# A change to a kernel

A Trainium2 kernel in raw Bass. Each change is traced through the code before it is run; then its result is given, and at the end why.

## The inputs

From the reference program:

~~~python
D_MODEL = 1024
BATCH = 1
SEQ = 512
DEPTH = 2
GLA_HEADS = 4
GLA_DK = 64
GLA_DV = 128
GLA_RANK = 16
GLA_TAU = 16.0
GLA_CHUNK = 64
DIFF_HEADS = 4
DIFF_DH = 64
DIFF_DV = 2 * DIFF_DH
Q_BLOCK = 128
A_QK = GLA_HEADS * GLA_DK
A_V = GLA_HEADS * GLA_DV
B_QK = DIFF_HEADS * 2 * DIFF_DH
B_V = DIFF_HEADS * DIFF_DV
EVEN_IN = 2 * A_QK + 2 * A_V + GLA_RANK + 2 * B_QK + B_V
EVEN_MIX = A_V + B_V
DIL_PATTERNS = ((128, 1), (512, 4), (2048, 16))
DIL_GROUPS = 3
DIL_HEADS = 4
DIL_DH = 128
ODD_IN = DIL_GROUPS * 3 * DIL_HEADS * DIL_DH
ODD_MIX = DIL_HEADS * DIL_DH
D_FF = 2816
CONV_W = 3
EPS = 1e-6
N_EVEN = (DEPTH + 1) // 2
N_ODD = DEPTH // 2
GRID_W = 64
CTX_LEN = 256
HEAD_DIM = 64
ATTN_WIDTH = D_MODEL // 2
N_Q_HEADS = ATTN_WIDTH // HEAD_DIM
N_KV_HEADS = 2
Q_GROUP = N_Q_HEADS // N_KV_HEADS
KV_WIDTH = N_KV_HEADS * HEAD_DIM
ATTN_SCALE = HEAD_DIM ** -0.5
ROPE_THETA = 10000.0
POOL_WINDOWS = (2, 4, 8, 16)
POOL_WIDTH = D_MODEL - ATTN_WIDTH
CHUNK = 128
N_MOD = 9
def setup_inputs(seed=0):
    out = dict(first_inputs(seed))
    for name, value in second_inputs(seed + 1).items():
        if name != "x":
            out[name + "_2"] = value
    return out
def setup_inputs(seed=0):
    import zlib
    import numpy as np
    out = dict(_drawn_inputs(seed))
    spreads = {}
    factors = {'norm_ffn': 2.999,
     'ev_b_a': 2.961,
     'ev_gla_gain': 6.311,
     'ev_dq_gain': 4.566,
     'ev_dk_gain': 4.969,
     'ev_lq1': 6.184,
     'ev_lk1': 8.0,
     'ev_diff_gain': 4.793,
     'od_q_gain': 8.0,
     'od_k_gain': 8.0,
     'ffn_conv_b': 6.192,
     'ctx_2': 8.0,
     'c_ctx_2': 4.253,
     'b_mod_2': 5.589,
     'norm_g_2': 3.245,
     'qk_norm_g_2': 8.0,
     'pool_scale_2': 8.0,
     'v_norm_g_2': 21.575,
     'b_sp_2': 31.081,
     'ev_lq2': 8.0,
     'ev_lk2': 8.0}
    for name, (base, spread) in spreads.items():
        noise = np.random.default_rng([zlib.crc32(name.encode()), seed]).standard_normal(out[name].shape)
        drawn = base * np.exp(spread * noise) if base else spread * noise
        out[name] = __import__('jax').numpy.asarray(drawn.astype(out[name].dtype))
    for name, factor in factors.items():
        out[name] = (out[name] * factor).astype(out[name].dtype)
    return out
~~~

## The kernel

This version passes the check below. Parts that the changes do not touch are left out, as marked.

~~~python
from contextlib import ExitStack
import numpy as np
import concourse.bass as bass
from concourse import mybir
F32 = mybir.dt.float32
F32R = mybir.dt.float32r
U32 = mybir.dt.uint32
ALU = mybir.AluOpType
ACT = mybir.ActivationFunctionType
AX_X = mybir.AxisListType.X
P = 128
D = 1024
DC = D // P
S = 512
TT = S // P
CTX = 256
FF = 2816
FC = FF // P
SLAB = 2048
WPOOL = 512
HW = SLAB // 2
NRANK = 8 * 16
HR = NRANK // 2
GROUPS = [(0, 8), (8, 16), (16, FC)]
EPS = 1e-6
N_MOD = 9
# ... lines 27 to 33 stand in the diff
_n = 0
for _name, _k in [("even_in", 13), ("even_out", 4), ("conv0", 34), ("odd_in0", 9), ("odd_in1", 9), ("odd_out", 4),
                  ("conv1", 34), ("ctx_ffn", 34), ("ffn00", 34), ("a_in", 4), ("ctx_kv", 1), ("a_in2", 1),
                  ("a_out", 4), ("ffn01", 34), ("ffn10", 34), ("c_in", 8), ("c_out", 4), ("ffn11", 34)]:
    PLAN[_name] = (_n, _k)
    _n += _k
NSLAB = _n
NORM_ROUND = {"mix0": None, "cffn0": ("even", 0), "mix1": ("conv0", 2), "cffn1": ("odd", 0), "ctx0": None,
              "m00": ("conv1", 2), "ctx1": ("ctx_ffn", 2), "m01": ("ffn00", 2), "m02": ("a", 0), "m10": ("ffn01", 2),
              "m11": ("ffn10", 2), "m12": ("c", 0)}
NORM = {n: i for i, n in enumerate(NORM_ROUND)}
HALVED = {"cffn0": ("even_out", 0, "conv0"), "mix1": ("conv0", 30, "odd_in0"), "cffn1": ("odd_out", 0, "conv1"),
          "m01": ("ffn00", 30, "a_in"), "m02": ("a_out", 0, "ffn01"), "m10": ("ffn01", 30, "ffn10"),
          "m11": ("ffn10", 30, "c_in"), "m12": ("c_out", 0, "ffn11")}
# ... lines 48 to 52 left out
SHORT = {PLAN["odd_out"][0] + _i: 4 * 256 for _i in range(4)}
for _name in ("conv0", "conv1", "ctx_ffn", "ffn00", "ffn01", "ffn10", "ffn11"):
    for _i in range(30, 34):
        SHORT[PLAN[_name][0] + _i] = 6 * 256
def columns_of(s):
    end = SHORT.get(s, SLAB)
    return (end // 2 if end <= SLAB // 2 else SLAB // 2), end
HS = S // 2
IN_CLASSES = ("mix1",)
def pool_part(s):
    for name, width in (("conv0", WPOOL), ("conv1", WPOOL), ("ctx_ffn", WPOOL // 2)):
        first, count = PLAN[name]
        if first <= s < first + count:
            return width
    return 0
def half_cols(norm, row, a):
    if norm not in IN_CLASSES:
        return row[:, a:a + HS]
    return row.rearrange("p (r n) -> p r n", r=4)[:, :, a // 4:(a + HS) // 4]
def by_class(norm, run):
    return run.rearrange("p (n r) -> p r n", r=4) if norm in IN_CLASSES else run
def class_blocks(norm, run):
    return run.rearrange("p (r n) -> p r n", r=4) if norm in IN_CLASSES else run
PAD_MID = 200
RSTD_SLOT = {n: 1 if n == "m00" else 0 for n in NORM}
TOKENS = {n: CTX if n in ("ctx0", "ctx1") else S for n in NORM}
SUMS = {n: [(c, 0, S) for c in range(4)] + [(c, a, a + HS) for a in (0, HS) for c in range(4, 8)] if n in HALVED
        else [(c, 0, TOKENS[n]) for c in range(8)] for n in NORM}
UNITS = {n: [(c, a, a + HS) for a in range(0, TOKENS[n], HS) for c in range(8)] for n in NORM}
# ... lines 82 to 93 left out
for _name, _k in [("even", 1), ("conv0", 3), ("odd", 1), ("conv1", 3), ("ctx_ffn", 3), ("ffn00", 3), ("a", 1),
                  ("ffn01", 3), ("ffn10", 3), ("c", 1), ("ffn11", 3)]:
# ... lines 96 to 100 left out
SPLIT = {}
_n = 0
for _name, _k in [("mix0", 16), ("even", 8), ("cffn0", 16), ("conv0", FC), ("mix1", 16), ("odd", 4), ("cffn1", 16),
                  ("conv1", FC), ("ctx0", 8), ("ctx_ffn", FC), ("ffn00", FC), ("m01", 16),
                  ("a", 8), ("m02", 16), ("ffn01", FC), ("m10", 16), ("ffn10", FC), ("m11", 16), ("c", 8), ("m12", 16),
                  ("ffn11", FC)]:
    SPLIT[_name] = (_n, _k)
# ... lines 108 to 110 left out
for _name, _k in [("eps", 1), ("norm_mix", 16), ("norm_ffn", 16), ("conv_w", 2 * 3 * 2 * FC), ("conv_b", 2 * 2 * FC),
# ... lines 112 to 121 left out
KA_ROT, KA_COS, KA_SIN, NROT, NA = 0, 128, 640, 1152, 1152 + 2048
NEG = -1e30
SM_MAX, SM_SUM = 8, 12
LN_EXP_SET = 6
LAMBDA_INIT = 0.2
# ... lines 127 to 132 stand in the diff
        self.c0, self.n = first, end - first
        self.k0 = PLAN[name][0] + slab_of_chunk(first)
        self.e = self.k0 + self.n - 1
        self.base = 0
# ... lines 137 to 142 left out
    def hi(self, k, what):
# ... lines 144 to 163 left out
for _name in SEVEN:
    for _a, _b in SEVEN_RUNS:
# ... lines 166 to 172 left out
MOD = {"conv0": (0, 44, 66, (3, 3, 3, 3, 3, 3, 3, 3)), "conv1": (22, 90, 112, (2, 2, 2, 2, 0, 0, 0, 0)),
       "ffn00": (None, None, 120, (3, 3, 1, 0, 3, 3, 1, 0)), "ffn01": (None, None, 134, (2, 2, 1, 0, 2, 2, 1, 0))}
# ... lines 175 to 193 left out
def build(nc, w_rank, stream, mod_stream, c_rows, params, xT, ctxT, keep, k_even, k_odd, k_a, w_a2, pool_w, w_spT, b_sp, out):
    def ts(i, n):
        return bass.ts(i, n)
    with ExitStack() as es:
        def sb(name, shape, dt=F32):
            return es.enter_context(nc.sbuf_tensor(name, shape, dt))
        def sem(name):
            return es.enter_context(nc.semaphore(name))
        def scope(tensors):
            made = []
            with ExitStack() as own:
                for name, shape, *dt in tensors:
                    made.append(own.enter_context(nc.sbuf_tensor(name, shape, dt[0] if dt else F32)))
            return made
        x = sb("x", [P, DC, S])
        h_hi = sb("h_hi", [P, DC, S], F32R)
# ... lines 210 to 213 left out
        stg_r, sq_r = scope([("stg_r", [P, 2, S], F32R), ("sq_r", [P, 2, S], F32R)])
# ... lines 215 to 233 left out
        _, mid_hi, mid_lo, sg, cg, cv = scope([
            ("below_mid", [P, PAD_MID]), ("mid_hi", [P, 2, 8, S], F32R), ("mid_lo", [P, 2, 8, S], F32R), ("sg", [P, 2, S]),
            ("cg", [P, 2, S]), ("cv", [P, 2, S])])
        _, cx = scope([("below_cx", [P, PAD_MID + 38 * S]), ("cx", [P, DC, CTX])])
        res = {S: x, CTX: cx}
        _, mx_hi, mx_lo = scope([("below_mx", [P, PAD_MID + 34 * S]), ("mx_hi", [P, 2, S], F32R), ("mx_lo", [P, 2, S], F32R)])
        _, xhi, _, xlo = scope([("below_xhi", [P, PAD_MID + 8 * S]), ("xhi", [P, 2, SLAB], F32R), ("below_xlo", [P, 8 * S]),
                                ("xlo", [P, 2, SLAB], F32R)])
# ... lines 242 to 248 stand in the diff
        def raw_a2(s):
            return raw[:, s % 2, R_A12:R_A12 + 1024].rearrange("p (b n) -> p b n", b=2)
        h_ctx = mid_lo[:, 1]
        stgh = stg[:].rearrange("p b (h n) -> p (b h) n", n=HS)
        (aq, ak, sag, bq, bk, av, bv, arT, wa2, ke, gt, decay, attm, gb, kk, kkT, gst) = scope([
# ... lines 254 to 257 left out
        _, u_hi, u_lo = scope([("below_u", [P, 4 * S]), ("u_hi", [P, DC, S], F32R), ("u_lo", [P, DC, S], F32R)])
        _, *dtmp = scope([("below", [P, 24 * S + S + 256 + NEVEN + 4 * S + 16 + 2 * S]),
                          ("dP", [P, 2, 2 * S]), ("dW", [P, 2, S]), ("dWT", [P, 2, S])])
        oq, okk, ov, ko, ko_r, oP, oW, oWT, oo = scope([
            ("oq", [P, 6, S]), ("okk", [P, 6, S]), ("ov", [P, 3, TT, 256]), ("ko", [P, NODD]), ("ko_r", [P, NODD], F32R),
            ("oP", [P, 2, 768]), ("oW", [P, 2, 768]), ("oWT", [P, 2, 768]), ("oo", [P, 4, S])])
        near_qlo, _, near_klo, _, _, near_qhi, near_khi = scope([
            ("near_qlo", [P, 2, S], F32R), ("below_klo", [P, 4 * S]), ("near_klo", [P, 2, S], F32R), ("above_klo", [P, 4 * S]),
            ("below_near", [P, 6 * S]), ("near_qhi", [P, 2, S], F32R), ("near_khi", [P, 2, S], F32R)])
        qa, kall, vall, pp, pa, pb, pd, _, ka, wpool, rot, aP, aW, aWT = scope([
# ... lines 268 to 270 left out
        _, q_hi = scope([("below_q_hi", [P, PAD_MID + 38 * S + 24]), ("q_hi", [P, 4, S], F32R)])
        _, k_hi = scope([("below_k_hi", [P, 24 * S + 224]), ("k_hi", [P, CTX + S], F32R)])
        q_lo, k_lo = scope([("q_lo", [P, 4, S], F32R), ("k_lo", [P, CTX + S], F32R)])
        v_rows = aWT[:, 3, :]
        _, krot = scope([("below_krot", [P, 34 * S + 224]), ("krot", [P, NROT])])
        _, hc_hi, hc_lo = scope([("below_hc", [P, 26 * S + 224]), ("hc_hi", [P, DC, CTX], F32R),
                                 ("hc_lo", [P, DC, CTX], F32R)])
        u, vt, wsp, bsp, sv, vss = scope([
# ... lines 279 to 294 left out
        lo_done = sem("lo_done")
# ... lines 296 to 334 left out
        near_hi = sem("near_hi")
        near_lo = sem("near_lo")
        pair_half = sem("pair_half")
        pair_act = sem("pair_act")
# ... lines 339 to 344 stand in the diff
        str_copy = sem("str_copy")
        str_sum = sem("str_sum")
        str_hi = sem("str_hi")
        str_lo = sem("str_lo")
# ... lines 349 to 354 left out
        def att_sems(n):
            return {k: sem(f"{n}_{k}") for k in ("scores", "negmax", "probs", "weights", "turned", "copied", "mixed",
                                                 "taken")}
        def hn_sems(n):
            return {k: sem(f"{n}_{k}") for k in ("sq", "hi", "lo", "stat", "rstd", "out")}
# ... lines 360 to 377 left out
        rope = {k: sem(f"rope_{k}") for k in ("rot", "done", "hi", "lo")}
# ... lines 379 to 385 left out
        def x_ready(e, norm, c, first_half=False):
# ... lines 387 to 397 left out
        ADAPTED = {"ctx0": (0, 0, 1), "ctx1": (1, 24, 1), "m00": (2, 0, 0), "m01": (3, 24, 0), "m02": (4, 48, 0),
                   "m10": (5, 72, 0), "m11": (6, 96, 0), "m12": (7, 120, 0)}
        def norm_scale(norm, c):
            if norm in PLAIN:
                return par[:, PLAIN[norm] + c:PLAIN[norm] + c + 1]
            return modA[:, ADAPTED[norm][0], c:c + 1]
        def norm_shift(norm, c):
            if norm in PLAIN:
# ... lines 406 to 411 stand in the diff
        def rot_bank(i):
            return aux[2 + i % 2][:] if i < 4 else aux[(HN["a"][0] + 4) % 2][:]
        def projections_taken(e, name):
            n = ("even_in", "odd_in0", "odd_in1", "a_in2").index(name) + 1
# ... lines 416 to 421 left out
        def pair_taken(e, s):
            k = PAIRS.index(s) + 1
# ... lines 424 to 427 left out
        def _(sp):
# ... lines 429 to 445 left out
            first = slab_of("conv1", 8)
            loads(2, first)
            sp.wait_ge(stg_ready, SPLIT["conv1"][0] + 1)
            sp.dma_start(cx[:], ctxT.rearrange("(c p) t -> p c t", p=P)).then_inc(ctx_loaded, 16)
            loads(first, NSLAB)
            for c in range(DC):
                sp.wait_ge(x_written, written(("ffn11", 2), c))
# ... lines 453 to 455 left out
        def _(pe):
# ... lines 457 to 475 left out
            def unit_ready(norm, u):
                pe.wait_ge(hi_done, SPLIT[norm][0] + u + 1)
                pe.wait_ge(lo_done, SPLIT[norm][0] + u + 1)
# ... lines 479 to 522 left out
            def slab_out(s, slot, a_hi, a_lo, K, T, js=(0, 1), split0=None, after={}, banks=None):
                slab_split(s)
                for kc in range(K):
                    if split0 is not None:
                        pe.wait_ge(hi_done, split0 + kc + 1)
                        pe.wait_ge(lo_done, split0 + kc + 1)
                    for j in js:
                        o = (banks or acc[slot])[j][:, 0:T]
                        hi, lo = w_tile(whi, slot, kc, j), w_tile(wlo, slot, kc, j)
# ... lines 532 to 630 left out
            def down_slab(s, chunks, split0=None, js=(0, 1)):
                slab_split(s)
                for kc, c in enumerate(chunks):
                    if split0 is not None:
                        pe.wait_ge(hi_done, split0 + c + 1)
                        pe.wait_ge(lo_done, split0 + c + 1)
# ... lines 637 to 641 left out
            def product(at, right_hi, right_lo, o, start, stop):
                for kc in range(4):
                    w = slice(at + kc * P, at + kc * P + P)
                    hi, lo, b_hi, b_lo = fhi[:, w], flo[:, w], right_hi(kc), right_lo(kc)
# ... lines 646 to 654 left out
            def seven_products(run):
# ... lines 656 to 662 left out
                pe.wait_ge(t_lo_done, 4 * (SEVEN.index(run.name) + 1))
# ... lines 664 to 700 left out
            def head_stats(name, tiles, width, T=S):
                for i in tiles:
# ... lines 703 to 710 left out
                    pe.wait_ge(hn["hi"], PARTS[n] + 1)
# ... lines 712 to 717 left out
            def attention(sems, n0, end, scores, nblocks, w_ap, mix, name, last_slab):
# ... lines 719 to 873 left out
            for ps in range(2):
# ... lines 875 to 893 left out
                def odd_mix(n):
                    hh, r = ODD_U[n % 8]
                    if r == 0 and n // 4 >= 2:
                        pe.wait_ge(stg_ready, SPLIT["odd"][0] + n // 4 - 1)
# ... lines 898 to 994 left out
            def a_mix(p):
                j, t = A_U[2 * p]
                if t == 0 and j >= 1:
                    pe.wait_ge(stg_ready, SPLIT["a"][0] + j)
# ... lines 999 to 1021 left out
            pe.wait_ge(stg_ready, SPLIT["a"][0] + 7)
# ... lines 1023 to 1051 left out
        def _(act):
# ... lines 1053 to 1058 left out
            def split_next(s, i2=0, halves=(0, 1)):
                if s + 2 < NSLAB:
                    mid, end = columns_of(s + 2)
# ... lines 1062 to 1065 left out
                    if 1 in halves:
                        A(whi[:, s % 2, mid:end], raw[:, s % 2, mid:end], ACT.Copy).then_inc(whi_done, 1)
            def square(norm, k):
                c, a, b = SUMS[norm][k]
                x_ready(act, norm, c, first_half=(a == 0 and b == HS and norm in HALVED))
# ... lines 1071 to 1087 left out
            def inv_rms(src, tmp, dst):
                link(A(tmp, src, ACT.Ln, bias=par[:, PC["eps"]:PC["eps"] + 1]))
                return A(dst, tmp, ACT.Exp, scale=-0.5)
            def inverse(name, k=0):
                a, b = (0, TOKENS[name]) if name not in HALVED else (k * HS, k * HS + HS)
# ... lines 1093 to 1095 left out
                r = rstd[:, RSTD_SLOT[name], a:b]
                inv_rms(aux[0][:, a:b], r, r).then_inc(rstd_ready, 1)
            def unit_hi(norm, u):
                c, a, b = UNITS[norm][u]
# ... lines 1100 to 1106 stand in the diff
                    A(dst, y, ACT.Copy).then_inc(hi_done, 1)
                else:
                    A(dst, y, ACT.Identity, bias=shift).then_inc(hi_done, 1)
            def halved(norm, then=None):
# ... lines 1111 to 1145 left out
            def head_square(n, src, T=S):
# ... lines 1147 to 1149 left out
                if n in PARTS:
                    act.wait_ge(hn["sq"], n + 1)
                    A(sq_hi(n, T), sq[:, n % 2, 0:T], ACT.Copy).then_inc(hn["hi"], 1)
# ... lines 1153 to 1186 left out
            def ffn(name, kind, T, layer, middle=None, early=None, each=None):
                s0, n0 = slab_of(name), SPLIT[name][0]
                def chunk(s, slot, c, i2, n, dst):
# ... lines 1190 to 1195 left out
                    if kind == "conv":
# ... lines 1197 to 1199 left out
                        A(cg[:, b, 0:T], g, ACT.Identity, scale=par[:, bass.ds(wc + 2 * 2 * FC + c + i2, 1)],
                          bias=par[:, bass.ds(bc + c + i2, 1)]).then_inc(center_done, 1)
                        A(cv[:, b, 0:T], v, ACT.Identity, scale=par[:, bass.ds(wc + 2 * 2 * FC + FC + c + i2, 1)],
                          bias=par[:, bass.ds(bc + FC + c + i2, 1)]).then_inc(center_done, 1)
# ... lines 1204 to 1265 left out
            def run_second(run):
# ... lines 1267 to 1272 left out
                act.wait_ge(t_lo_done, 4 * (SEVEN.index(run.name) + 1))
                take_a(run, k)
            def take_a(run, k):
# ... lines 1276 to 1278 left out
                A(copy_a, acc[k % 2][0][:, 0:HS], ACT.Copy).then_inc(str_copy, 1)
# ... lines 1280 to 1286 left out
            def ffn_seven(name, middle=None, late=None):
                s0, n0 = slab_of(name), SPLIT[name][0]
                runs = [r for r in RUNS if r.name == name]
                def silu_table():
                    A(small[:, 63:64], par[:, PC["eps"]:PC["eps"] + 1], ACT.Silu)
# ... lines 1292 to 1300 stand in the diff
                    act.wait_ge(stg_ready, n - 1)
# ... lines 1302 to 1308 stand in the diff
                    c = run.chunk(k)
                    n, last = n0 + c, k == run.e
                    if not last:
                        act.wait_ge(str_prod, run.product(k, "Q1"))
                        act.wait_ge(raw_loaded[(k + 1) % 2], 16 * ((k + 1) // 2 + 1))
                        A(fhi[:, W_A21:W_A21 + 512], raw[:, (k + 1) % 2, R_A21:R_A21 + 512], ACT.Copy).then_inc(str_hi, 1)
                    act.wait_ge(str_prod, run.product(k, "Q7"))
                    if run.base or k > run.k0:
                        act.wait_ge(str_block, run.block(k - 1, "C12") if k > run.k0 else 3 * run.base)
                    A(copy_r3, acc[k % 2][1][:, 0:HS], ACT.Copy).then_inc(str_copy, 1)
# ... lines 1319 to 1323 left out
                    A(copy_b, acc[k % 2][0][:, 0:HS], ACT.Copy).then_inc(str_copy, 1)
# ... lines 1325 to 1329 left out
                    else:
                        mid, end = columns_of(k + 1)
# ... lines 1332 to 1334 left out
                        A(whi[:, (k + 1) % 2, mid:end], raw[:, (k + 1) % 2, mid:end], ACT.Copy).then_inc(whi_done, 1)
                    act.wait_ge(str_block, run.block(k, "C21"))
                    act.wait_ge(stg_ready, n - 1)
                    A(sg[:, n % 2, 0:HS], c21, ACT.Silu).then_inc(str_silu, 1)
# ... lines 1339 to 1343 left out
                    A(sg[:, n % 2, HS:], acc[k % 2][0][:, 0:HS], ACT.Silu).then_inc(silu_done, 1)
                    if not last:
                        act.wait_ge(wlo_pool_done, k + 2)
                        A(fhi[:, W_W:W_W + 512], zw[:, 1], ACT.Copy).then_inc(whi_done, 1)
                    else:
                        next_split(k)
# ... lines 1350 to 1355 stand in the diff
                        middle()
                        silu_table()
                for r, run in enumerate(runs):
                    for k in run.slabs():
# ... lines 1360 to 1378 left out
            def attention(sems, n0, end, width, ncomp, p_ap, wt_ap, last_slab, after=None, only_first=False,
                          first=True):
                def expo(n):
# ... lines 1382 to 1386 left out
                    for c in range(ncomp):
                        w = width(n)
                        last = A(p_ap[:, b, c * S:c * S + w], scores[:, c * S:c * S + w], ACT.Exp,
                                 bias=small[:, SM_MAX + 2 * b + c:SM_MAX + 2 * b + c + 1],
# ... lines 1391 to 1447 left out
            def gla_pair(p):
# ... lines 1449 to 1453 left out
                A(kk[:, p, :], gt[:, 1, :], ACT.Ln, bias=ones[:, 0:1]).then_inc(gla["abs"], 1)
# ... lines 1455 to 1461 left out
            def pair_out(s, dst0, dst2):
                act.wait_ge(pair_half, PAIRS.index(s) + 1)
# ... lines 1464 to 1522 left out
            for ps in range(2):
# ... lines 1524 to 1548 left out
                def odd_hi(j):
                    act.wait_ge(stg_ready, SPLIT["odd"][0] + j + 1)
# ... lines 1551 to 1554 left out
                attention(sem_odd, 8 * ps, 8 * ps + 8, lambda n: 768, 1, oP, oWT, slab_of(nm, 8), odd_units,
                          first=False)
# ... lines 1557 to 1608 left out
            for i in range(2):
                act.wait_ge(rope["done"], i + 1)
                A(q_hi[:, i, :], qa[:, i, :], ACT.Copy).then_inc(rope["hi"], 1)
            take("a_in", 3, pp[:, 0, 8:8 + S])
            head_inverse(HN["a"][0] + 4)
            for i in range(2, 4):
                act.wait_ge(rope["done"], i + 1)
                A(q_hi[:, i, :], qa[:, i, :], ACT.Copy).then_inc(rope["hi"], 1)
# ... lines 1617 to 1625 left out
            A(k_hi[:, CTX:], kall[:, CTX:], ACT.Copy).then_inc(rope["hi"], 1)
            act.wait_ge(hn["out"], HN["ctx"][0] + 1)
            A(k_hi[:, 0:CTX], kall[:, 0:CTX], ACT.Copy).then_inc(rope["hi"], 1)
# ... lines 1629 to 1677 left out
            for i in range(2):
                s = slab_of("c_in", 2 + 2 * i)
                split_next(s)
                for t in range(TT):
                    if t == 0:
                        act.wait_ge(pair_half, PAIRS.index(s) + 1)
# ... lines 1684 to 1703 left out
            def c_hi(j):
                act.wait_ge(stg_ready, SPLIT["c"][0] + j + 1)
# ... lines 1706 to 1718 left out
        def _(dve):
# ... lines 1720 to 1725 left out
            def split_next(s, i2=0, halves=(0, 1)):
                if s + 2 < NSLAB:
                    mid, end = columns_of(s + 2)
                    if 0 in halves and pool_part(s) < mid:
                        dve.wait_ge(whi_half, s + 1 + i2)
                        dve.wait_ge(slab_done, s + 1 + i2)
                        w = slice(pool_part(s), mid)
# ... lines 1733 to 1741 left out
                    w = slice(mid, end)
                    V.tensor_tensor(wlo[:, s % 2, w], raw[:, s % 2, w], whi[:, s % 2, w].bitcast(F32),
                                    ALU.subtract).then_inc(wlo_done, 1)
            def stg_free(n):
                if n >= 2:
                    dve.wait_ge(hi_done, n - 1)
                    dve.wait_ge(lo_done, n - 1)
# ... lines 1749 to 1756 left out
            def add_square(norm, k):
# ... lines 1758 to 1761 left out
                V.tensor_tensor(ss[:, a:b], ss[:, a:b], sq[:, k % 2, a:b], ALU.add).then_inc(sum_done, 1)
            def unit_y(norm, u):
                c, a, b = UNITS[norm][u]
                n = SPLIT[norm][0]
# ... lines 1766 to 1782 stand in the diff
                if shift is None:
                    V.tensor_tensor(dst, y, hi, ALU.subtract).then_inc(lo_done, 1)
                else:
                    V.scalar_tensor_tensor(out=dst, in0=y, scalar=shift, in1=hi, op0=ALU.add, op1=ALU.subtract)\
                        .then_inc(lo_done, 1)
            def units(norm):
                cnt = len(UNITS[norm])
# ... lines 1790 to 1794 left out
            def residual_half(s, r, gate, first_half, order):
# ... lines 1796 to 1799 left out
                a = 0 if first_half else HS
                for j in range(2):
# ... lines 1802 to 1804 left out
                    ps = acc[s % 2][j][:, 0:HS] if first_half else aux[s - slab_of(*HALVED_AT[r])][:, j * HS:j * HS + HS]
                    y = x[:, c, a:a + HS]
                    if gate is None:
                        ins = V.tensor_tensor(y, ps, y, ALU.add)
                    else:
                        ins = V.scalar_tensor_tensor(out=y, in0=ps, scalar=gates[:, gate, c:c + 1], in1=y, op0=ALU.mult,
                                                     op1=ALU.add)
                    ins.then_inc(x_written, 1)
            def halved(norm, gate):
                r, s0 = NORM_ROUND[norm], slab_of(*HALVED[norm][:2])
                halves = 2 * list(HALVED).index(norm)
# ... lines 1816 to 1871 left out
            def sum_xy(run, k):
                r = raw[:, k % 2]
                dve.wait_ge(raw_loaded[k % 2], 16 * (k // 2 + 1))
                V.tensor_tensor(xy, r[:, R_A11:R_A11 + 512].unsqueeze(1).to_broadcast([P, 2, 512]), r.rearrange("p (b n) -> p b n", b=2)[:, :, R_A12:R_A12 + 512],
                                ALU.add).then_inc(str_sum, 1)
            def sum_z(run, k):
                dve.wait_ge(str_sum, run.sums(k, "XY"))
                V.tensor_tensor(zw[:, 0], xy[:, 0], raw[:, k % 2, R_A21:R_A21 + 512], ALU.add).then_inc(str_sum, 1)
            def sum_w(run, k):
                dve.wait_ge(str_sum, run.sums(k, "Z"))
                V.tensor_tensor(zw[:, 1], zw[:, 0], raw[:, k % 2, R_A22:R_A22 + 512], ALU.add).then_inc(wlo_pool_done, 1)
            def run_first(run):
# ... lines 1884 to 1886 left out
                dve.wait_ge(t_lo_done, 4 * (SEVEN.index(run.name) + 1))
                sum_xy(run, k)
                dve.wait_ge(str_hi, run.hi(k, "A21"))
# ... lines 1890 to 1893 left out
                dve.wait_ge(str_hi, run.hi(k, "Z"))
# ... lines 1895 to 1899 left out
            def run_second(run):
                k = run.k0
                dve.wait_ge(str_hi, run.hi(k, "XY"))
# ... lines 1903 to 1910 left out
                elif s + 1 in RUN_AT:
                    run_second(RUN_AT[s + 1])
                else:
                    split_next(s)
# ... lines 1915 to 1921 stand in the diff
                    ins.then_inc(t_summed, 1)
# ... lines 1923 to 1929 stand in the diff
                    t_step(V.tensor_tensor(t(0), t(0), h(h_lo, 0, 0), ALU.add))
                    dve.wait_ge(t_summed, done[0])
                    t_step(V.tensor_tensor(t(0), t(0), h(h_lo, 0, 1), ALU.subtract))
                    t_step(V.tensor_tensor(t(2), h(h_hi, 0, 1), h(h_hi, 1, 1), ALU.subtract))
                    dve.wait_ge(t_summed, done[0])
                    t_step(V.tensor_tensor(t(2), t(2), h(h_lo, 0, 1), ALU.add))
                    dve.wait_ge(t_summed, done[0])
                    t_step(V.tensor_tensor(t(2), t(2), h(h_lo, 1, 1), ALU.subtract))
                def t_second():
                    dve.wait_ge(t_summed, t0 + 3)
                    t_step(V.scalar_tensor_tensor(out=t(1), in0=t(0), scalar=-1.0, in1=h(h_hi, 1, 1), op0=ALU.mult,
                                                  op1=ALU.subtract))
                    dve.wait_ge(t_summed, done[0])
                    t_step(V.tensor_tensor(t(1), t(1), h(h_lo, 1, 1), ALU.subtract))
                    dve.wait_ge(t_summed, done[0])
# ... lines 1945 to 1954 stand in the diff
                    dve.wait_ge(lo_done, n - 1)
                def normal(c):
                    s, n = s0 + slab_of_chunk(c), n0 + c
                    dve.wait_ge(silu_done, SILU_CH[name] + c + 1)
                    free(n)
# ... lines 1960 to 1971 stand in the diff
                    V.tensor_tensor(mid_of(c)[1], stg[:, (n0 + c) % 2, :], mid_of(c)[0].bitcast(F32), ALU.subtract)\
                        .then_inc(lo_done, 1)
                def seven(run, k):
                    c = run.chunk(k)
# ... lines 1976 to 1978 left out
                    if not last:
                        sum_xy(run, k + 1)
                        dve.wait_ge(str_hi, run.hi(k + 1, "A21"))
# ... lines 1982 to 1989 left out
                    V.tensor_tensor(c21, aux[k % 2][:, 0:HS], copy_a, ALU.add).then_inc(str_block, 1)
                    dve.wait_ge(str_prod, run.product(k, "Q5"))
                    dve.wait_ge(str_copy, run.copy(k, "R3"))
                    V.tensor_tensor(c12, copy_r3, bank[0][:, 0:HS], ALU.subtract).then_inc(str_block, 1)
                    if not last:
                        dve.wait_ge(str_hi, run.hi(k + 1, "XY"))
                        w_low_two(W_X, xy).then_inc(str_lo, 1)
                        dve.wait_ge(str_hi, run.hi(k + 1, "Z"))
# ... lines 1998 to 2003 left out
                    V.tensor_tensor(c11, bank[1][:, 0:HS], copy_b, ALU.subtract).then_inc(str_block, 1)
                    dve.wait_ge(str_silu, run.base + k - run.k0 + 1)
                    dve.wait_ge(str_block, run.block(k, "C11"))
                    free(n)
                    V.tensor_tensor(stg[:, n % 2, 0:HS], sg[:, n % 2, 0:HS], c11, ALU.mult)
# ... lines 2009 to 2012 left out
                    V.tensor_tensor(stg[:, n % 2, HS:], sg[:, n % 2, HS:], c12, ALU.mult).then_inc(stg_ready, 1)
                    if not last:
                        dve.wait_ge(whi_done, k + 2)
                        w_low(W_W, zw[:, 1]).then_inc(str_lo, 1)
# ... lines 2017 to 2022 stand in the diff
                        middle()
                for r, run in enumerate(runs):
                    for k in run.slabs():
                        seven(run, k)
# ... lines 2027 to 2045 left out
            def mod_bias(name):
# ... lines 2047 to 2049 left out
                if up_at is not None:
                    runs += [(up_at, FC, 2), (extra_at, FC, 1)]
                for m0, n, ws in runs:
                    b0 = PC["b_mod"] + m0
                    for w in range(ws):
                        link(V.tensor_tensor(modT[:, m0:m0 + n, w], modT[:, m0:m0 + n, w], par[:, b0:b0 + n], ALU.add))
            adapted = [0]
            def adapt(norms, halves):
                for n, ly, j, w in norms:
                    k = 72 * ly + 8 * (3 * j + 1)
                    g = par[:, PC["norm_g"] + 24 * ly + 8 * j:PC["norm_g"] + 24 * ly + 8 * j + 8]
                    V.scalar_tensor_tensor(out=modA[:, n, :], in0=modT[:, k:k + 8, w], scalar=1.0, in1=g, op0=ALU.add,
# ... lines 2062 to 2068 left out
            def ffn(name, kind, T, layer, gate, middle=None, early=None, each=None):
                s0, n0 = slab_of(name), SPLIT[name][0]
                def chunk(s, slot, c, i2, n):
                    b = n % 2
                    g, v = acc[slot][0], acc[slot][1]
                    if kind == "conv":
                        wc = PC["conv_w"] + layer * 3 * 2 * FC
                        k0 = CONV_CH[name] + c
                        for h, (buf, ps) in enumerate(((cg, g), (cv, v))):
                            dve.wait_ge(center_done, 2 * k0 + h + 1 + 2 * i2)
                            for tap, sh in ((1, 1), (0, 2)):
                                if sh == 2:
                                    dve.wait_ge(tap_done, 4 * k0 + 2 * h + 1 + 4 * i2)
                                V.scalar_tensor_tensor(
                                    out=buf[:, b, sh:T], in0=ps[:, 0:T - sh],
                                    scalar=par[:, bass.ds(wc + tap * 2 * FC + h * FC + c + i2, 1)],
                                    in1=buf[:, b, sh:T], op0=ALU.mult, op1=ALU.add).then_inc(tap_done, 1)
# ... lines 2086 to 2099 left out
                    dve.wait_ge(lo_done, n - 1 + i2)
# ... lines 2101 to 2143 left out
            def square_lo(name, i, T=S):
                n = HN[name][0] + i
                dve.wait_ge(hn["hi"], PARTS[n] + 1)
# ... lines 2147 to 2160 left out
            def attention(sems, n0, end, ncomp, p_ap, w_ap, nblocks, after, last_slab, only_first=False):
# ... lines 2162 to 2297 left out
            def pair_out(s, dst1, dst3):
                dve.wait_ge(pair_half, PAIRS.index(s) + 1)
# ... lines 2300 to 2369 left out
            dve.wait_ge(stg_ready, SPLIT["even"][0] + 4)
# ... lines 2371 to 2377 left out
            def gla_lo(j):
                dve.wait_ge(hi_done, n0 + j + 1)
                V.tensor_tensor(h_lo[:, j, :], sag[:, j, :], h_hi[:, j, :].bitcast(F32), ALU.subtract).then_inc(lo_done, 1)
# ... lines 2381 to 2386 left out
            def free(i):
                stg_free(n0 + 4 + i)
            def diff_lo(j):
                dve.wait_ge(hi_done, n0 + 5 + j)
                V.tensor_tensor(h_lo[:, 4 + j, :], stg[:, (n0 + j) % 2, :], h_hi[:, 4 + j, :].bitcast(F32),
                                ALU.subtract).then_inc(lo_done, 1)
# ... lines 2393 to 2404 left out
            for ps in range(2):
# ... lines 2406 to 2439 left out
                def odd_lo(j):
                    dve.wait_ge(hi_done, SPLIT["odd"][0] + j + 1)
                    V.tensor_tensor(h_lo[:, j, :], oo[:, j, :], h_hi[:, j, :].bitcast(F32), ALU.subtract)\
                        .then_inc(lo_done, 1)
# ... lines 2444 to 2495 left out
            def rotary(i):
# ... lines 2497 to 2502 left out
                V.tensor_tensor(t_, rot[:, 0, :], rot[:, 1, :], ALU.add).then_inc(rope["done"], 1)
            def q_low(i):
                dve.wait_ge(rope["hi"], i + 1)
                V.tensor_tensor(q_lo[:, i, :], qa[:, i, :], q_hi[:, i, :].bitcast(F32), ALU.subtract)\
                    .then_inc(rope["lo"], 1)
            def k_low(at, hi_count):
                dve.wait_ge(rope["hi"], hi_count)
# ... lines 2510 to 2623 left out
            def c_lo(j):
                dve.wait_ge(hi_done, n0 + j + 1)
                V.tensor_tensor(h_lo[:, j, :], u[:, j, :], h_hi[:, j, :].bitcast(F32), ALU.subtract).then_inc(lo_done, 1)
# ... lines 2627 to 2640 left out
        def _(pool):
# ... lines 2642 to 2656 left out
            def split_h(name, T=S, first=0, count=8):
                for c in range(first, first + count):
                    n = SPLIT[name][0] + c
                    pool.wait_ge(hi_done, n + 1)
                    G.tensor_tensor(h_lo[:, c, 0:T], stg[:, n % 2, 0:T], h_hi[:, c, 0:T].bitcast(F32), ALU.subtract)\
                        .then_inc(lo_done, 1)
            def ffn(name, T):
                s0, n0 = slab_of(name), SPLIT[name][0]
                def up(s, c0, cnt, slot_mid):
                    with pool.Fori(0, cnt // 2) as i:
                        for j in range(2):
# ... lines 2668 to 2672 left out
                            G.tensor_tensor(dst,
                                            stg[:, (n0 + c0 + j) % 2, 0:T].unsqueeze(1),
                                            mid_hi[:, slot_mid, bass.ds(2 * i + j, 1), 0:T].bitcast(F32),
                                            ALU.subtract).then_inc(lo_done, 1)
# ... lines 2677 to 2727 left out
def ffn_slabs_seven(up, down):
    (a0, b0), (a1, b1), (a2, b2) = GROUPS
    first = SEVEN_RUNS[0][0]
# ... lines 2731 to 2864 left out
~~~

## The check

Each version is built for the chip and then run in the instruction-level simulator with its race detector on. The run must end, and the outputs must be finite and agree with the reference within bounds. A version can fail by a data race, a semaphore race, a deadlock, NaN or inf, wrong values, a read of memory that it has not written, or a refusal by the build. The simulator fills memory that was never written with NaN and refuses most reads of bytes that still belong to an earlier tile.

## Change 1, to the kernel above

~~~diff
--- before.py
+++ after.py
@@ -27,7 +27,7 @@
 DIL = (1, 4, 16)
 POOL_WINDOWS = (2, 4, 8, 16)
 SEVEN = ('ffn00', 'ffn01', 'ffn10', 'ffn11')
-SEVEN_RUNS = [(6, 10), (10, 18), (18, FC)]
+SEVEN_RUNS = [(4, 10), (10, 18), (18, FC)]
 def slab_of_chunk(c):
     return c if c < 10 else c + 4 if c < 18 else c + 8
 PLAN = {}
@@ -127,6 +127,9 @@
 SILU_CH = {n: FC * i for i, n in enumerate(["conv0", "conv1", "ctx_ffn", "ffn00", "ffn01", "ffn10", "ffn11"])}
 CONV_CH = {"conv0": 0, "conv1": FC}
 NBLOCK = 2 * N_MOD * DC
+WHOLE = {"m02": "ffn01", "m10": "ffn10", "m12": "ffn11"}
+T_BASE = {"ffn00": 0, "ffn01": 10, "ffn10": 14, "ffn11": 18}
+T_COUNT = {n: (3, 8, 6, 10) if n == "ffn00" else (1, 3, 2, 4) for n in T_BASE}
 class Run:
     def __init__(self, name, r, first, end):
         self.name, self.r = name, r
@@ -242,7 +245,8 @@
         t_hi, t_lo = [v[:].rearrange("p e (i n) -> p (e i) n", i=2) for v in (xhi, xlo)]
         fhi, flo = [v[:].rearrange("p s n -> p (s n)") for v in (whi, wlo)]
         _, t_all = scope([("below_t_all", [P, PAD_MID + 24 * S]), ("t_all", [P, 4, 2 * S])])
-        t_sum = [t_all[:, i, :] for i in range(4)]
+        _, h_all = scope([("below_h_all", [P, PAD_MID + 34 * S]), ("h_all", [P, 4, 2 * S])])
+        t_sum = {n: [(t_all if n == "ffn00" else h_all)[:, i, :] for i in range(4)] for n in SEVEN}
         xy, zw = sq[:], rstd[:]
         copy_a, copy_b, copy_r3, c21 = [crow[:, 1, i * HS:i * HS + HS] for i in range(4)]
         c12, c11 = ss[:, 0:HS], ss[:, HS:]
@@ -339,6 +343,7 @@
         pair_dve = sem("pair_dve")
         stored = sem("stored")
         t_summed = sem("t_summed")
+        t_whole = sem("t_whole")
         t_hi_done = sem("t_hi_done")
         t_lo_done = sem("t_lo_done")
         str_prod = sem("str_prod")
@@ -406,6 +411,12 @@
                 return None
             _, k, w = ADAPTED[norm]
             return modT[:, k + c, w:w + 1]
+        def normed(norm, u):
+            c, a, b = UNITS[norm][u]
+            if norm not in WHOLE:
+                return class_blocks(norm, stgh[:, u % 4, :])
+            i = ((0, 2), (3, 1))[c // 4][a // HS]
+            return h_all[:, i, HS * (c % 4):HS * (c % 4) + HS]
         def mid_of(c):
             i = c if c < 10 else c - 8 if c < 16 else c - 16
             return (mid_hi[:, 0, i], mid_lo[:, 0, i]) if i < 8 else (mx_hi[:, i - 8], mx_lo[:, i - 8])
@@ -1100,7 +1111,7 @@
                 n = SPLIT[norm][0] + u
                 act.wait_ge(stg_ready, n + 1)
                 shift = norm_shift(norm, c)
-                dst, y = half_cols(norm, h_hi[:, c, :], a), class_blocks(norm, stgh[:, u % 4, :])
+                dst, y = half_cols(norm, h_hi[:, c, :], a), normed(norm, u)
                 if norm == "ctx0":
                     dst = h_ctx[:, c, 0:CTX]
                 if shift is None:
@@ -1292,9 +1303,14 @@
                 def mid_high(c):
                     act.wait_ge(stg_ready, n0 + c + 1)
                     A(mid_of(c)[0], stg[:, (n0 + c) % 2, :], ACT.Copy).then_inc(hi_done, 1)
+                def whole(norm, c):
+                    act.wait_ge(lo_done, SPLIT[norm][0] + 8 + c + 1)
+                    w = slice(HS * (c % 4), HS * (c % 4) + HS)
+                    y = h_all[:, 0:3:2, w] if c < 4 else h_all[:, 1:4:2, w]
+                    A(y, y, ACT.Identity, bias=norm_shift(norm, c)).then_inc(t_whole, 1)
                 def t_high(i):
-                    act.wait_ge(t_summed, 10 * SEVEN.index(name) + (3, 8, 6, 10)[i])
-                    A(t_hi[:, i, :], t_sum[i], ACT.Copy).then_inc(t_hi_done, 1)
+                    act.wait_ge(t_summed, T_BASE[name] + T_COUNT[name][i])
+                    A(t_hi[:, i, :], t_sum[name][i], ACT.Copy).then_inc(t_hi_done, 1)
                 def normal(c):
                     s, n = s0 + slab_of_chunk(c), n0 + c
                     act.wait_ge(slab_done, s + 1)
@@ -1302,7 +1318,10 @@
                     A(sg[:, n % 2, :], acc[s % 2][0], ACT.Silu).then_inc(silu_done, 1)
                     next_split(s)
                     mid_high(c)
-                    if c == 2:
+                    if c < 2 and name == "ffn00":
+                        t_high(c)
+                        t_high(c + 2)
+                    if c == 1 and name != "ffn00":
                         for i in (0, 2, 1, 3):
                             t_high(i)
                 def seven(run, k):
@@ -1350,6 +1369,10 @@
                         mid_high(c)
                 if middle:
                     silu_table()
+                for norm in WHOLE:
+                    if WHOLE[norm] == name:
+                        for c in range(8):
+                            whole(norm, c)
                 for c in range(runs[0].c0):
                     normal(c)
                     if middle and c == 1:
@@ -1766,17 +1789,17 @@
                 dve.wait_ge(rstd_ready, STAT_AT[norm] + (u // 8 if norm in HALVED else 0) + 1)
                 x_ready(dve, norm, c)
                 free = n - 1 if u < 2 else n if u < 4 else n + u - 3
-                if free > 0:
+                if free > 0 and norm not in WHOLE:
                     dve.wait_ge(hi_done, free)
                     dve.wait_ge(lo_done, free)
-                V.scalar_tensor_tensor(out=class_blocks(norm, stgh[:, u % 4, :]),
+                V.scalar_tensor_tensor(out=normed(norm, u),
                                        in0=by_class(norm, res[TOKENS[norm]][:, c, a:b]), scalar=norm_scale(norm, c),
                                        in1=by_class(norm, rstd[:, RSTD_SLOT[norm], a:b]), op0=ALU.mult, op1=ALU.mult)\
                     .then_inc(stg_ready, 1)
             def unit_lo(norm, u):
                 c, a, b = UNITS[norm][u]
                 dve.wait_ge(hi_done, SPLIT[norm][0] + u + 1)
-                y, hi = class_blocks(norm, stgh[:, u % 4, :]), half_cols(norm, h_hi[:, c, :], a).bitcast(F32)
+                y, hi = normed(norm, u), half_cols(norm, h_hi[:, c, :], a).bitcast(F32)
                 dst, shift = half_cols(norm, h_lo[:, c, :], a), norm_shift(norm, c)
                 if norm == "ctx0":
                     hi, dst = h_ctx[:, c, 0:CTX].bitcast(F32), h_ctx[:, c, CTX:]
@@ -1915,7 +1938,7 @@
             def ffn_seven(name, gate, early=None, middle=None):
                 s0, n0 = slab_of(name), SPLIT[name][0]
                 runs = [r for r in RUNS if r.name == name]
-                t0 = 10 * SEVEN.index(name)
+                t0 = T_BASE[name]
                 done = [t0]
                 def t_step(ins):
                     done[0] += 1
@@ -1923,7 +1946,7 @@
                 def h(buf, row, half):
                     return buf[:, 4 * row:4 * row + 4, half * HS:half * HS + HS].bitcast(F32)
                 def t(i):
-                    return t_sum[i].rearrange("p (c n) -> p c n", n=HS)
+                    return t_sum[name][i].rearrange("p (c n) -> p c n", n=HS)
                 def t_first():
                     t_step(V.tensor_tensor(t(0), h(h_hi, 0, 0), h(h_hi, 0, 1), ALU.subtract))
                     dve.wait_ge(t_summed, done[0])
@@ -1945,10 +1968,20 @@
                     t_step(V.tensor_tensor(t(3), t(1), h(h_hi, 1, 0), ALU.add))
                     dve.wait_ge(t_summed, done[0])
                     t_step(V.tensor_tensor(t(3), t(3), h(h_lo, 1, 0), ALU.add))
-                def t_low():
-                    for j, i in enumerate((0, 2, 1, 3)):
+                def t_whole_first():
+                    dve.wait_ge(t_whole, 8 * list(WHOLE.values()).index(name) + 8)
+                    t_step(V.tensor_tensor(t(0), t(0), t(2), ALU.subtract))
+                    t_step(V.tensor_tensor(t(2), t(2), t(1), ALU.subtract))
+                def t_whole_second():
+                    dve.wait_ge(t_summed, t0 + 2)
+                    t_step(V.scalar_tensor_tensor(out=t(1), in0=t(0), scalar=-1.0, in1=t(1), op0=ALU.mult,
+                                                  op1=ALU.subtract))
+                    dve.wait_ge(t_summed, t0 + 3)
+                    t_step(V.tensor_tensor(t(3), t(1), t(3), ALU.add))
+                def t_low(first, end):
+                    for j, i in list(enumerate((0, 2, 1, 3)))[first:end]:
                         dve.wait_ge(t_hi_done, 4 * SEVEN.index(name) + j + 1)
-                        V.tensor_tensor(t_lo[:, i, :], t_sum[i], t_hi[:, i, :].bitcast(F32), ALU.subtract)\
+                        V.tensor_tensor(t_lo[:, i, :], t_sum[name][i], t_hi[:, i, :].bitcast(F32), ALU.subtract)\
                             .then_inc(t_lo_done, 1)
                 def free(n):
                     dve.wait_ge(hi_done, n - 1)
@@ -1960,12 +1993,16 @@
                     V.tensor_tensor(stg[:, n % 2, :], sg[:, n % 2, :], acc[s % 2][1], ALU.mult).then_inc(stg_ready, 1)
                     next_split(s)
                     mid_low(c)
-                    if c == 1:
-                        t_first()
-                    if c == 2:
+                    if c == 0 and name == "ffn00":
                         t_second()
-                    if c == 3:
-                        t_low()
+                        t_low(0, 2)
+                    if c == 1 and name == "ffn00":
+                        t_low(2, 4)
+                    if c == 0 and name != "ffn00":
+                        t_whole_first()
+                        t_whole_second()
+                    if c == 1 and name != "ffn00":
+                        t_low(0, 4)
                 def mid_low(c):
                     dve.wait_ge(hi_done, n0 + c + 1)
                     dve.wait_ge(lo_done, n0 + c)
@@ -2017,6 +2054,8 @@
                     else:
                         next_split(k)
                         mid_low(c)
+                if name == "ffn00":
+                    t_first()
                 for c in range(runs[0].c0):
                     normal(c)
                     if middle and c == 1:
~~~

### Trace

1. The diff, in order.
   - `SEVEN_RUNS` starts at chunk 4 instead of 6.
   - New tables are `WHOLE`, `T_BASE` and `T_COUNT`.
   - `h_all` is [P,4,1024] F32 at `PAD_MID + 34*S`. `t_sum` becomes a dict: `t_all` for ffn00, `h_all` for the rest.
   - New semaphore `t_whole`.
   - `normed()` picks the buffer for the normalised value. `unit_hi`, `unit_y` and `unit_lo` use it.
   - ACT gets `whole` and new `t_high` counts and places.
   - `unit_y` drops the `free` waits for m02, m10 and m12.
   - DVE runs `t_first` ahead of the loop for ffn00, adds `t_whole_first` and `t_whole_second`, and slices `t_low`.

2. Memory of `h_all`, in units of S=512 words after `PAD_MID`. `mid_hi` is 0-16, `mid_lo` 16-32, `sg` 32-34, `cg` 34-36, `cv` 36-38. `mx_hi` is 34-36, `mx_lo` 36-38 and `cx` 38-42. `h_all` covers 34-42, ending exactly where `cx` ends, so this scope does not go above `cx`.

3. Does `h_all` destroy live `cx`? ffn00 keeps `t_all` at 24-32, so `cx` stays intact through ffn00. The first `h_all` write is in m02, after a_out starts. By then `q_hi` at `38*S + 24` has already been laid over `cx`. `q_hi` feeds the attention that produces a_out's input, and `unit_y` comes after `rstd_ready` and `x_ready`, thus after a_out products. The visible tenants are dead.

4. Do `mx_hi` and `mx_lo` collide with it? `mid_of(8)` and `mid_of(9)` use them. Group (8,16) is reduced in slabs 22 to 25, since `slab_of_chunk(18)` is 26. m10 starts at slab 30 of ffn01, after those reads. In the new round chunk 8 is stored long after `t_low(0, 4)` at chunk 1. ACT's `mid_high(8)` follows a `stg_ready` increment that DVE issues after `t_low`. No overlap in time there.

5. `normed` indices. With c<4, a=0 gives 0 and a=HS gives 2; with c>=4, a=0 gives 3 and a=HS gives 1. `whole` takes `h_all[:, 0:3:2, w]` (0,2) for c<4 and `h_all[:, 1:4:2, w]` (1,3) otherwise, shape [P,2,256]. Both token halves of chunk c receive the shift once. In and out are the same F32 SBUF elements, a legal activation.

6. Is `whole` ordered with `unit_lo`, which still needs the unshifted y? The units run c=0..7 for half 0 and then for half 1. `whole` waits `lo_done` at `SPLIT[norm][0] + 8 + c + 1`, which is unit 8+c; unit c is earlier. Each `unit_lo` waits its `hi_done`, so the ACT read is covered as well. Closed for c=0, 4 and 7 alike.

7. Dropped waits. The `free` pair guarded the four `stgh` quarters. For WHOLE norms, sixteen units go to sixteen distinct 256-word pieces: 16*256 = 4096 words = 8S. Nothing is reused within the norm. ffn01's `normal(0)` still writes `stg` only after `free(n)`. `lo_done` ordering still has all of the prior splits behind it, because the x being normalised came from products that consumed them.

8. Algebra. The old code made t0=h00-h01, t2=h01-h11, t1=-t0-h11 and t3=t1+h10. The new initial contents are t0=h00, t2=h01, t1=h11, t3=h10. `t(0)-t(2)`, `t(2)-t(1)`, `-t(0)-t(1)` and `t(1)+t(3)` give the same four sums. Their order is right: t1 is consumed by t2 before t1 changes.

9. DVE hazards among these. Operation 1 reads t2 and operation 2 overwrites it with no wait. This is write after read, not read after write. The Trainium skill on the Vector engine says the next operation starts only after the pipe empties; its warning concerns data written and then read, and it does not say that an overwrite may go without a wait. Operation 2 does not read t0. Operation 3 waits `t0 + 2`, covering t0 and the earlier t1 read; operation 4 waits `t0 + 3`.

10. Counts. ffn00 makes ten steps: t0 at 3, t2 at 6, t1 at 8, t3 at 10, matching (3,8,6,10). The others make four: t0 at 1, t2 at 2, t1 at 3, t3 at 4, matching (1,3,2,4). Bases 0, 10, 14, 18 are cumulative. `t_whole` waits are 8, 16, 24, with eight increments per round.

11. ffn00, first trips. DVE: `t_first` (steps 1-6), then `normal(0)`, whose `mid_low` needs ACT's `mid_high(0)`. ACT does that before `t_high(0)` and `t_high(2)`, which wait 3 and 6, already issued by DVE. DVE then runs `t_second` to step 10 and `t_low(0, 2)`, waiting `t_hi_done` 1 and 2 for t0 and t2. In chunk 1 ACT produces t1 and t3, and DVE waits 3 and 4. No cycle.

12. `t_lo` sits at 24-32, the same bytes as `t_all`. `t_low(0, 2)` therefore replaces t0 and t2 in place. t0's last sum reader was step 7, and `t_second` has waited past it. ACT's copies are covered by `t_hi_done`. t1 and t3 are untouched until `t_low(2, 4)`.

13. Is `t_first` too early? Its `h_lo` operands come only after a wait on its own first step, which follows the earlier DVE work. Its target is `mid_lo[:, 1]`, also `h_ctx`. If the last ctx_ffn residual precedes it, every PE read is over. The m00 placement and the use of `early` are left out, so this order is unseen.

14. Other rounds. ACT runs `whole` before `normal(0)`, and DVE waits for it inside `normal(0)` after `mid_low(0)`. ACT needs nothing later from DVE for `whole`. `t_high` for all four comes after `mid_high(1)`, then `t_low(0, 4)` in DVE chunk 1. No cycle.

15. A run starting at 4. Preparation moves to `next_split` of chunks 2 and 3, where `run_first` waits `t_lo_done` 4*(index+1). All four were issued by the end of chunk 1. Slot parity is unchanged (6 and 4 are both even). `range(runs[0].c0)` is 0..3, so `c == 1` for `middle` still occurs. `ffn_slabs_seven` reads `SEVEN_RUNS[0][0]`, so the host order follows. What `middle` does with `sq`, `rstd` and `ss` is left out; overwriting them now begins two chunks sooner.

16. Weighing. Every printed count, index and byte range agrees. The riskiest new access is the in-place shift of `h_all`, closed by `act.wait_ge(lo_done, SPLIT[norm][0] + 8 + c + 1)`. Residual risk is a data race in unprinted places: an unseen tenant or prefetch in 34-42, the early `t_first`, or `middle` beside the earlier run. No printed line leads to one, so the forecast is a pass.

Verdict before the run: it passes the check (chance of passing: 75 in 100).

### Result

The version passed the check. It also gave the right result on a Trainium2 chip.

## Why change 1 passed

A near version read memory that it had not written, or went out of bounds:

~~~text
RuntimeError: Attempt to read data for sbuf tensor xlo (id: 44) accessed memory that's potentially conflicting with
  - t_all (line 209, 
~~~

From that version to this one (the hunks that bear on the fault; 4 others are left out):

~~~diff
--- before.py
+++ after.py
@@ -1306,9 +1307,9 @@
                     act.wait_ge(lo_done, SPLIT[norm][0] + 8 + c + 1)
                     w = slice(HS * (c % 4), HS * (c % 4) + HS)
-                    y = t_all[:, 0:3:2, w] if c < 4 else t_all[:, 1:4:2, w]
+                    y = h_all[:, 0:3:2, w] if c < 4 else h_all[:, 1:4:2, w]
                     A(y, y, ACT.Identity, bias=norm_shift(norm, c)).then_inc(t_whole, 1)
                 def t_high(i):
                     act.wait_ge(t_summed, T_BASE[name] + T_COUNT[name][i])
-                    A(t_hi[:, i, :], t_sum[i], ACT.Copy).then_inc(t_hi_done, 1)
+                    A(t_hi[:, i, :], t_sum[name][i], ACT.Copy).then_inc(t_hi_done, 1)
                 def normal(c):
                     s, n = s0 + slab_of_chunk(c), n0 + c
@@ -1943,5 +1947,5 @@
                     return buf[:, 4 * row:4 * row + 4, half * HS:half * HS + HS].bitcast(F32)
                 def t(i):
-                    return t_sum[i].rearrange("p (c n) -> p c n", n=HS)
+                    return t_sum[name][i].rearrange("p (c n) -> p c n", n=HS)
                 def t_first():
                     t_step(V.tensor_tensor(t(0), h(h_hi, 0, 0), h(h_hi, 0, 1), ALU.subtract))
@@ -1997,6 +2001,6 @@
                     if c == 0 and name != "ffn00":
                         t_whole_first()
+                        t_whole_second()
                     if c == 1 and name != "ffn00":
-                        t_whole_second()
                         t_low(0, 4)
                 def mid_low(c):
~~~

`xlo` begins after `PAD_MID + 8 * S`, 8S of `xhi` and 8S of `below_xlo`. It therefore fills 24S to 32S past the pad, exactly the bytes of `t_all`. It serves as `t_lo`, but its [P, 2, SLAB] F32R shape matches `whi` and `wlo`, so likely it also holds weight slabs.

All three `WHOLE` norms are in `HALVED`, where first-half units can be written while second-half products remain. The near version's `normed` is not printed, but its `whole` shifted the values in `t_all`, so `unit_y` must have written the normalised values there. A later read of `xlo` then met bytes owned by `t_all`, as the message says. The reading instruction is not named; first-half products on saved weights are the likely one.

Here `normed` returns `h_all[:, i, ...]` at 34S to 42S, disjoint from `xlo`. Printed tenants of those bytes include `q_hi` and `krot` of the attention round, the last 24 words of `hc_lo`, `cg` and `cv`, used by conv rounds, `mx_hi` and `mx_lo`, used by `mid_of(8)` and `mid_of(9)`, and `cx`. The last group, chunks 16 to 21, maps to indices 0 to 5 of `mid_hi` and `mid_lo`, so down products still pending do not read `h_all`.

ffn00 keeps `t_all`: its input norm m00 is not in `WHOLE`, and its sums are formed in `ffn_seven`. The ownership rule comes from the message; the byte ranges come from the code.

The trace in hindsight. Steps 2 to 4 decided it by placing `h_all`, but no step asked what else reads `xlo` while m02, m10 or m12 is written, the risk the near version hit. Step 3, "thus after a_out products", is too wide: m02 is `HALVED`, and the `rstd_ready` wait of `unit_y` counts by `u // 8`, so the first eight units need only the first half's statistic; the body of `x_ready` is left out. The tenant list of steps 2 and 3 also omits `krot`, which starts 24 words past the start of `h_all`, and the last 24 words of `hc_lo`, so "The visible tenants are dead" was not checked for them. Step 9 has the Trainium skill say "only after the pipe empties"; its Vector page adds that an instruction that is not held starts earlier. The pass and the chip's right result leave no sign of a fault in the doubts of steps 13 and 15. Those steps, and the dead-tenant claim of step 3, rested partly on left-out lines.

To carry over. When a change writes a norm's output into an aliased scratch buffer earlier than before, list every name laid over those bytes and check its readers in the half-finished previous round, not only in the round that consumes the new data.
